# A change to a kernel

A Trainium2 kernel in raw Bass. Each change is traced through the code before it is run; then its result is given, and at the end why.

## The inputs

From the reference program:

~~~python
D_MODEL = 1024
BATCH = 1
SEQ = 512
DEPTH = 2
MIX_WIDTH = D_MODEL
MLA_HEADS = 8
MLA_NOPE_DIM = 64
MLA_ROPE_DIM = 32
MLA_V_DIM = 64
MLA_Q_LORA = 384
MLA_KV_LORA = 256
MLA_WIDTH = MLA_HEADS * MLA_V_DIM
ROPE_THETA = 10000.0
Q_BLOCK = 128
CONV_CH = MIX_WIDTH - MLA_WIDTH
CONV_GROUPS = 8
CONV_K = 31
IN_COLS = MLA_Q_LORA + MLA_KV_LORA + MLA_ROPE_DIM + 2 * CONV_CH
D_FF = 2816
FFN_CONV_K = 3
EPS = 1e-6
N_MIXERS = 2
N_SSD_LAYERS = (DEPTH + 1) // 2
N_HGRN_LAYERS = DEPTH // 2
SSD_EXPAND = 2
SSD_D_INNER = SSD_EXPAND * D_MODEL
SSD_HEAD_DIM = 64
SSD_N_HEADS = SSD_D_INNER // SSD_HEAD_DIM
SSD_N_GROUPS = 4
SSD_HEADS_PER_GROUP = SSD_N_HEADS // SSD_N_GROUPS
SSD_D_STATE = 128
SSD_CONV_WIDTH = 4
SSD_CHUNK = 128
SSD_BC_DIM = SSD_N_GROUPS * SSD_D_STATE
SSD_CONV_DIM = SSD_D_INNER + 2 * SSD_BC_DIM
SSD_IN_DIM = SSD_D_INNER + SSD_CONV_DIM + SSD_N_HEADS
HGRN_EXPAND = 128
HGRN_N_HEADS = D_MODEL // HGRN_EXPAND
HGRN_HEAD_V = D_MODEL // HGRN_N_HEADS
def setup_inputs(seed=0):
    out = dict(first_inputs(seed))
    for name, value in second_inputs(seed + 1).items():
        if name != "x":
            out[name + "_2"] = value
    return out
def setup_inputs(seed=0):
    import zlib
    import numpy as np
    out = dict(_drawn_inputs(seed))
    spreads = {}
    factors = {'g_mix': 8.0,
     'g_q': 8.0,
     'g_kv': 8.0,
     'b_dw_conv': 4.575,
     'g_conv_ln': 8.0,
     'b_conv_ln': 8.0,
     'g_ffn': 4.776,
     'b_dw_ffn': 4.981,
     'g_final': 2.945,
     'ssd_conv_b_2': 6.57,
     'ssd_d_2': 8.0,
     'ssd_norm_w_2': 8.0,
     'hgrn_norm_w_2': 8.0}
    for name, (base, spread) in spreads.items():
        noise = np.random.default_rng([zlib.crc32(name.encode()), seed]).standard_normal(out[name].shape)
        drawn = base * np.exp(spread * noise) if base else spread * noise
        out[name] = __import__('jax').numpy.asarray(drawn.astype(out[name].dtype))
    for name, factor in factors.items():
        out[name] = (out[name] * factor).astype(out[name].dtype)
    return out
~~~

## The kernel

This version passes the check below. Parts that the changes do not touch are left out, as marked.

~~~python
import math
from contextlib import ExitStack
import numpy as np
import concourse.bass as bass
from concourse import mybir
F32 = mybir.dt.float32
F32R = mybir.dt.float32r
I32 = mybir.dt.int32
U8 = mybir.dt.uint8
ALU = mybir.AluOpType
ACT = mybir.ActivationFunctionType
AX = mybir.AxisListType.X
P = 128
S = 512
TT = S // P
D = 1024
KD = D // P
DEPTH = 2
HEADS, NOPE, ROPE, VDIM = 8, 64, 32, 64
QK = NOPE + ROPE
Q_LORA, KV_LORA = 384, 256
KQ, KKV = Q_LORA // P, KV_LORA // P
CONV_CH, CONV_K = 512, 31
CT = CONV_CH // P
CPAD = CONV_K // 2
D_FF = 2816
FT = D_FF // P
# ... lines 28 to 30 left out
BLK = 8 * P
R = 4
GN = 0
PL = GN + 8 * (DEPTH + 1)
L_GQ, L_GKV = 0, KQ
L_CW = L_GKV + KKV
L_CB = L_CW + CT * CONV_K
# ... lines 38 to 40 left out
L_FW = L_GF + KD
L_FB = L_FW + 2 * FT * 3
LPC = L_FB + 2 * FT
# ... lines 44 to 47 left out
GROUPS, SH, HD, STATE, SCONV = 4, 32, 64, 128, 4
# ... lines 49 to 70 left out
IN_ORDER = ["a0", "g0", "a1", "g1", "kv0", "kv1", "q0", "q1", "q2", "kr", "a2", "g2", "a3", "g3"]
T_KV, T_Q, T_KR = 4, 6, 9
# ... lines 73 to 78 stand in the diff
O_UQ = O_KV + W_KV
O_WO = O_UQ + W_UQ
O_UP = O_WO + W_O
O_DN = O_UP + W_UP
assert LBLK % R == 0 and O_UP % R == 0 and O_WO % R == 0
# ... lines 84 to 90 left out
B_PG = [B_ML[0] + 2 * F2, 0]
# ... lines 92 to 95 left out
NBLK = NB1 + B_PG[1] + 10
# ... lines 97 to 114 left out
def program(nc, xT, wts, prm_d, pos_d, ident_d, tri_d, lev_d, pT, out):
    es = ExitStack()
    with es:
        def sem(name):
            return es.enter_context(nc.semaphore(name))
        top = [16512]
        def at(name, shape, dt=F32, off=None):
            size = int(np.prod(shape[1:])) * mybir.dt.size(dt)
            if off is None:
                off = top[0]
                top[0] += (size + 31) // 32 * 32
            return nc.alloc_sbuf_tensor_at(name, shape, dt, offset=off), off
        w_raw, _ = at("w_raw", [P, R, BLK])
        w_hi, _ = at("w_hi", [P, R, BLK], F32R)
        w_lo, _ = at("w_lo", [P, R, BLK], F32R)
        xres, _ = at("xres", [P, KD, S])
        x_hi, o_xhi = at("x_hi", [P, KD, S], F32R)
        x_lo, o_xlo = at("x_lo", [P, KD, S], F32R)
        ident, _ = at("ident", [P, P])
        ones, _ = at("ones", [P, P])
        rope_cs, _ = at("rope_cs", [P, S])
        rstd, _ = at("rstd", [P, S])
        root, o_root = at("root", [P, S])
        ssum, o_ssum = at("ssum", [P, S])
        sq, o_sq = at("sq", [P, 2, S])
        prm, _ = at("prm", [P, NPRM, 1])
        epsc, _ = at("epsc", [P, 1])
        pool_tick, _ = at("pool_tick", [P, 2])
        epsq, _ = at("epsq", [P, 1])
        negmax, _ = at("negmax", [P, 2, TT])
        rowinv, _ = at("rowinv", [P, TT])
        ones_r, o_onr = at("ones_r", [P, P], F32R)
        eps2, _ = at("eps2", [P, 1])
        lbt, _ = at("lbt", [P, 3, HH])
        big = top[0]
        v_sb, _ = at("v_sb", [P, TT, HEADS, VW], F32, o_xhi)
        o_sb, _ = at("o_sb", [P, 2, TT, P], F32, o_xhi + TT * HEADS * VW * 4)
        p_t, _ = at("p_t", [P, 2, TT, S], F32, o_xlo)
        k_hi, _ = at("k_hi", [P, HEADS, S], F32R)
        k_lo, _ = at("k_lo", [P, HEADS, S], F32R)
        upad, _ = at("upad", [P, CT, S + 2 * CPAD])
        yconv, o_yc = at("yconv", [P, CT, S])
        u_hi, o_uhi = at("u_hi", [P, CT, S], F32R)
        u_lo, _ = at("u_lo", [P, CT, S], F32R)
        kvf, _ = at("kvf", [P, KKV, S], F32, o_uhi)
# ... lines 160 to 168 stand in the diff
        g_sb, _ = at("g_sb", [P, S], F32, o_qhi + 2048)
        sg_sb, _ = at("sg_sb", [P, S], F32, o_qhi + 4096)
        qf, _ = at("qf", [P, S])
        wtmp, _ = at("wtmp", [P, S], F32, o_yc + 3 * 2048)
        krlo, _ = at("krlo", [P, S], F32R, o_qhi + 6144)
        mixer_end = top[0]
        top[0] = big
        f_hi, _ = at("f_hi", [P, FT, S], F32R)
        f_lo, _ = at("f_lo", [P, FT, S], F32R)
        xn, _ = at("xn", [P, 2, S])
        yz0, _ = at("yz0", [P, 2, S], F32, o_sq)
        yz1, _ = at("yz1", [P, 1, S])
        yz2, _ = at("yz2", [P, 1, S], F32, o_ssum)
        yz = [(yz0[:, 0, :], yz0[:, 1, :]), (yz1[:, 0, :], yz2[:, 0, :])]
        sgz, _ = at("sgz", [P, S], F32, o_root)
# ... lines 184 to 187 left out
        yt, _ = at("yt", [P, 2, S])
        bT, _ = at("bT", [P, S])
        cT, _ = at("cT", [P, S])
        xs, _ = at("xs", [P, GT, S])
        zt, _ = at("zt", [P, GT, S])
        xdt, _ = at("xdt", [P, TT, GT * P])
        cb, _ = at("cb", [P, CW])
        seg, _ = at("seg", [P, 2, CW])
        ysq, _ = at("ysq", [P, GT, S])
        cs, _ = at("cs", [P, S])
        csT, _ = at("csT", [P, TT, SH])
        dtT, _ = at("dtT", [P, TT, SH])
        sel, _ = at("sel", [P, 2 * GH])
        aex, _ = at("aex", [P, 1])
        tri, _ = at("tri", [P, P], F32, o_onr)
        ginv, _ = at("ginv", [P, S], F32, o_root + 2048)
        ssd_end = top[0]
        dtw = [at(f"dtw{i}", [P, S], F32, o_y + (8 + i) * 2048)[0] for i in range(8)]
        y2_hi, _ = at("y2_hi", [P, 8, S], F32R, o_work)
        y2_lo, _ = at("y2_lo", [P, 8, S], F32R, o_work + 16384)
        top[0] = big
        a_hi, _ = at("a_hi", [P, HF, S], F32R)
        a_lo, _ = at("a_lo", [P, HF, S], F32R)
        rl, _ = at("rl", [P, 2, S])
        sqf, _ = at("sqf", [P, 2, S])
        pf, _ = at("pf", [P, KP, S])
        p_hi, _ = at("p_hi", [P, KP, S], F32R)
        p_lo, _ = at("p_lo", [P, KP, S], F32R)
        sgp, _ = at("sgp", [P, 2, S])
        mlp_end = top[0]
        top[0] = big
        o_hi, _ = at("o_hi", [P, HH, S], F32R)
        o_lo, _ = at("o_lo", [P, HH, S], F32R)
        qT, _ = at("qT", [P, S])
        sk, _ = at("sk", [P, S])
        kw, _ = at("kw", [P, 2, S])
        qw, _ = at("qw", [P, 2, S])
        fch, _ = at("fch", [P, 2, 2 * S])
        vT, _ = at("vT", [P, S])
        vt, _ = at("vt", [P, TT, P])
        sgh, _ = at("sgh", [P, 2, S])
        dg, _ = at("dg", [P, TT, P])
        offd, _ = at("offd", [P, 2, 384])
        osq, _ = at("osq", [P, S])
        ov, _ = at("ov", [P, S])
        rn, _ = at("rn", [P, S])
        lev, _ = at("lev", [P, DIAG, P], I32)
# ... lines 235 to 237 left out
        ps = [es.enter_context(nc.psum_tensor(f"ps{i}", [P, S], F32)) for i in range(8)]
        s_x, s_prm, s_id = sem("s_x"), sem("s_prm"), sem("s_id")
        w_loaded = [sem(f"w_loaded{i}") for i in range(R)]
        w_rounded = [sem(f"w_rounded{i}") for i in range(R)]
        w_split = [sem(f"w_split{i}") for i in range(R)]
        w_used = [sem(f"w_used{i}") for i in range(R)]
        acc_ready = sem("acc_ready")
        acc_free = [sem(f"acc_free{i}") for i in range(4)]
# ... lines 246 to 250 left out
        sum_ready = sem("sum_ready")
# ... lines 252 to 254 left out
        rope_ready, ang_ready = sem("rope_ready"), sem("ang_ready")
        kvf_ready, kvn_ready, kv_round, kv_split = sem("kvf_ready"), sem("kvn_ready"), sem("kv_round"), sem("kv_split")
# ... lines 257 to 268 stand in the diff
                                                         sem("sgz_ready"))
        f_ready, f_round, f_split = sem("f_ready"), sem("f_round"), sem("f_split")
# ... lines 271 to 297 left out
        def _(sp):
# ... lines 299 to 302 left out
            for s in range(R):
                sp.dma_start(w_raw[:, s, :], wts[s]).then_inc(w_loaded[s], 16)
            with sp.Fori(1, NBLK // R) as i:
                for s in range(R):
                    sp.wait_ge(w_split[s], i)
                    sp.dma_start(w_raw[:, s, :], wts[i * R + s]).then_inc(w_loaded[s], 16)
            for s in range(NBLK % R):
                sp.wait_ge(w_split[s], NBLK // R)
                sp.dma_start(w_raw[:, s, :], wts[NBLK // R * R + s]).then_inc(w_loaded[s], 16)
            sp.wait_ge(out_ready, KD)
            sp.dma_start(out.rearrange("(t p) s -> p t s", p=P), xres[:, :, :]).then_inc(s_out, 16)
# ... lines 314 to 336 stand in the diff
                s = n[1] % R
                pe.wait_ge(w_split[s], n[0] + (n[1] // R + 1))
                return s
            passed = [R - 1]
            def three(out, whi, wlo, xhi, xlo, first, last):
                mm = nc.tensor.matmul(out, whi, xhi, start=first, stop=False)
                if passed:
                    mm.then_inc(w_used[passed.pop(0)], 1)
                mm = nc.tensor.matmul(out, whi, xlo, start=False, stop=False)
                if passed:
                    mm.then_inc(w_used[passed.pop(0)], 1)
                return nc.tensor.matmul(out, wlo, xhi, start=False, stop=last)
            uses = [0] * 4
            def bank(b, base):
                pe.wait_ge(acc_free[b], base + uses[b])
                uses[b] += 1
            def stat(out, l, k):
# ... lines 354 to 360 stand in the diff
            pe.wait_ge(s_id, 16)
            with pe.Fori(0, DEPTH) as l:
                lb = l * (LBLK // R)
                for t in range(W_IN):
# ... lines 365 to 367 left out
                    for kt in range(KD):
                        if t == 0:
                            pe.wait_ge(x_split, l * 2 * KD + (kt + 1))
                        mm = three(ps[b][:, :], w_hi[:, s, kt * P:(kt + 1) * P], w_lo[:, s, kt * P:(kt + 1) * P],
                                   x_hi[:, kt, :], x_lo[:, kt, :], kt == 0, kt == KD - 1)
                    mm.then_inc(acc_ready, 1)
# ... lines 374 to 391 stand in the diff
                    bank(0, l * BU[0] + 1)
                    s = block_in((lb, O_UQ + h // 2))
                    for kt in range(KQ):
                        c = (h % 2) * Q_LORA + kt * P
                        mm = three(ps[0][:, :], w_hi[:, s, c:c + P], w_lo[:, s, c:c + P],
                                   cq_hi[:, kt, :], cq_lo[:, kt, :], kt == 0, kt == KQ - 1)
                    mm.then_inc(acc_ready, 1)
# ... lines 399 to 411 stand in the diff
                    n = 4 * h + qt
                    if qt == 0:
                        pe.wait_ge(q_round, l * HEADS + (h + 1))
                    if n == 0:
                        for b in (1, 2):
                            pe.wait_ge(acc_free[b], l * BU[b] + 1 + uses[b])
                        pe.wait_ge(k_split, l * HEADS + HEADS)
                        pe.wait_ge(kr_split, l * 2 + 2)
                    if n >= 2:
                        pe.wait_ge(max_ready, l * 32 + (n - 1))
# ... lines 422 to 454 stand in the diff
                    for qt in range(TT):
                        mm = nc.tensor.transpose(ps[0][:, qt * P:(qt + 1) * P], o_sb[:, p % 2, qt, :], ident[:, :])
                    mm.then_inc(ot_done, 1)
                pe.wait_ge(cq_split, l * KQ + KQ)
                query(0)
# ... lines 460 to 464 left out
                coarse(0, 2)
                values(3)
                passed += [s0, s1]
                coarse(0, 3)
# ... lines 469 to 493 stand in the diff
                                else:
                                    pe.wait_ge(u_split, l * CT + (kt + 1))
                            c = ((m - m0) * 4 + kt) * P
                            yh, yl = (u_hi[:, kt, :], u_lo[:, kt, :]) if half else (k_hi[:, 2 * kt, :], k_lo[:, 2 * kt, :])
                            mm = three(ps[b][:, :], w_hi[:, s, c:c + P], w_lo[:, s, c:c + P], yh, yl,
# ... lines 499 to 595 left out
            with pe.Fori(0, GROUPS // 2) as i:
                for j in range(2):
# ... lines 598 to 620 left out
                    for r in range(GH):
# ... lines 622 to 626 left out
                        pr, r0 = r // 2, (r % 2) * HD
# ... lines 628 to 770 left out
        def _(act):
# ... lines 772 to 776 left out
            NSQ = KKV + KQ + CT + 2 * KD
# ... lines 778 to 787 left out
            with act.Fori(0, DEPTH) as l:
                lq = l * NSQ + KD
                lr = l * 5
                pc = l * LPC + PL
                def sqrt(bank, k, n, widen=1):
                    act.wait_ge(stat_ready, l * 6 + (k + (2 if k >= 3 else 1)))
                    act.wait_ge(root_used, lr + (k + 1))
                    nc.scalar.activation(root[:, :], bank, ACT.Sqrt, bias=(epsc if widen == 1 else epsq)[:, :],
                                         scale=widen / n).then_inc(root_ready, 1)
                sqrt(ps[4][:, :], 0, D)
                def sigmoid(c):
                    act.wait_ge(gate_ready, l * CT + (c + 1))
                    nc.scalar.activation(sg_sb[:, :], g_sb[:, :], ACT.Sigmoid).then_inc(sig_ready, 1)
                sigmoid(0)
                sigmoid(1)
                for i in range(KKV):
                    act.wait_ge(kvf_ready, l * KKV + (i + 1))
                    square(i, lq + i, kvf[:, i, :])
                sqrt(ps[4][:, :], 1, KV_LORA)
                act.wait_ge(kvn_ready, l * KKV + KKV)
                for i in range(KKV):
                    nc.scalar.activation(kv_hi[:, i, :], kvf[:, i, :], ACT.Copy).then_inc(kv_round, 1)
# ... lines 810 to 844 stand in the diff
                        act.wait_ge(pv_done, l * HEADS + (h - 1))
# ... lines 846 to 855 stand in the diff
                nc.scalar.activation(k_hi[:, HEADS - 2, :], ps[0][:, :], ACT.Copy).then_inc(o_round, 1)
                for c in range(CT):
                    act.wait_ge(yc_ready, l * CT + (c + 1))
                    square(c, lq + (KKV + KQ + c), yconv[:, c, :])
                sqrt(ps[7][:, :], 3, CONV_CH)
                for c in range(CT):
                    act.wait_ge(ln_ready, l * CT + (c + 1))
                    nc.scalar.activation(yconv[:, c, :], yconv[:, c, :], ACT.Silu,
                                         bias=prm[:, pc + (L_LB + c), :]).then_inc(u_ready, 1)
                    act.wait_ge(u_ready, l * CT + (c + 1))
# ... lines 866 to 876 left out
                for i in range(FT):
                    for z in range(2):
# ... lines 879 to 882 left out
                        nc.scalar.activation(yz[i % 2][z], ps[2 * (i % 2) + z][:, :], ACT.Identity,
                                             bias=prm[:, pc + (L_FB + f), :],
                                             scale=prm[:, pc + (L_FW + 1 + f * 3), :]).then_inc(y0_ready, 1)
# ... lines 886 to 979 left out
            def query(h):
                act.wait_ge(acc_ready, X_H + 4 * h + 2)
                if h:
                    act.wait_ge(hd_done, h)
                AC.activation(qT[:, :], ps[1][:, :], ACT.Copy).then_inc(q2_ready, 1)
# ... lines 985 to 1026 left out
        def _(dve):
# ... lines 1028 to 1032 left out
            def add_square(i, last, n, sums):
                dve.drain()
                dve.wait_ge(x_sq, n + 1)
                if i == 0:
                    if not (isinstance(sums, int) and sums == 0):
                        dve.wait_ge(stat_ready, sums)
                    ins = V.tensor_copy(ssum[:, :], sq[:, i % 2, :])
                else:
                    ins = V.tensor_tensor(ssum[:, :], ssum[:, :], sq[:, i % 2, :], ALU.add)
                ins.then_inc(sq_used, 1)
                if last:
                    dve.drain().then_inc(sum_ready, 1)
            NSQ = KKV + KQ + CT + 2 * KD
# ... lines 1046 to 1091 left out
            with dve.Fori(0, DEPTH) as l:
                la = l * A_ALL
                lq = l * NSQ + KD
                pc = l * LPC + PL
# ... lines 1096 to 1100 left out
                    V.reciprocal(rstd[:, :], root[:, :]).then_inc(root_used, 1)
                    dve.drain()
# ... lines 1103 to 1172 stand in the diff
                V.tensor_tensor(a_sb[64:96, :], ps[b][96:128, :], wtmp[96:128, :], ALU.mult)
                V.tensor_tensor(qf[96:128, :], ps[b][96:128, :], wtmp[96:128, :], ALU.mult)
# ... lines 1175 to 1207 stand in the diff
                    V.tensor_tensor(qf[:, :], ps[0][:, :], rope_cs[:, :], ALU.mult).then_inc(qf_ready, 1)
                    dve.drain().then_inc(acc_free[0], 1)
                def query_split(h):
                    dve.wait_ge(q_round, l * HEADS + (h + 1))
                    V.tensor_tensor(q_lo[:, h % 2, :], qf[:, :], q_hi[:, h % 2, :].bitcast(F32),
                                    ALU.subtract).then_inc(q_split, 1)
                def row_max(h, qt):
# ... lines 1215 to 1226 stand in the diff
                    V.reciprocal(rowinv[:, :].unsqueeze(2), o[:, :, VDIM:])
                    dve.drain()
                    V.tensor_tensor(o_sb[:, h // 2 % 2, :, (h % 2) * VDIM:(h % 2 + 1) * VDIM], o[:, :, 0:VDIM],
                                    rowinv[:, :].unsqueeze(2).to_broadcast([P, TT, VDIM]), ALU.mult).then_inc(o_read, 1)
                def o_lo_part(p):
                    dve.wait_ge(o_round, l * 4 + (p + 1))
                    V.tensor_tensor(k_lo[:, 2 * p, :], ps[0][:, :], k_hi[:, 2 * p, :].bitcast(F32),
# ... lines 1234 to 1276 stand in the diff
                for c in range(CT):
                    V.scalar_tensor_tensor(yconv[:, c, :], ps[6][:, :], -1.0 / CONV_CH, yconv[:, c, :], ALU.mult,
                                           ALU.add).then_inc(yc_ready, 1)
                for c in range(CT):
# ... lines 1281 to 1636 left out
    stream, prm = [], []
# ... lines 1638 to 1704 left out
    return np.ascontiguousarray(np.concatenate(stream)), np.ascontiguousarray(np.concatenate(prm, axis=1))
# ... lines 1706 to 1725 left out
    ins = {k: np.asarray(v) for k, v in inputs.items()}
    stream, prm = lay_out(ins)
# ... lines 1728 to 1743 left out
~~~

## The check

Each version is built for the chip and then run in the instruction-level simulator with its race detector on. The run must end, and the outputs must be finite and agree with the reference within bounds. A version can fail by a data race, a semaphore race, a deadlock, NaN or inf, wrong values, a read of memory that it has not written, or a refusal by the build. The simulator fills memory that was never written with NaN and refuses most reads of bytes that still belong to an earlier tile.

## Change 1, to the kernel above

~~~diff
--- before.py
+++ after.py
@@ -73,6 +73,11 @@
 W_O_ORDER = [(0, 0), (0, 2), (0, 4), (1, 0), (1, 2), (1, 4), (0, 6), (1, 6)]
 W_O_BANK = [0, 1, 2, 3, 4, 5, 0, 1]
 VW = VDIM + 1
+K_BANK = [2, 3, 0, 1]
+POOL_CH = 1
+CONV_BY_DVE = [0, 2, 3]
+POOL_TAPS = {10: 1, 11: 1, 12: 1, 13: 1, 15: 2, 16: 10, 17: 6, 18: 4, 19: 5}
+M0 = 272
 W_IN, W_KV, W_UQ, W_O, W_UP, W_DN = 14, 2, 4, 8, 2 * FT, 24
 LBLK = W_IN + W_KV + W_UQ + W_O + W_UP + W_DN
 O_KV = W_IN
@@ -160,9 +165,10 @@
         cqf, _ = at("cqf", [P, KQ, S], F32, o_uhi + 2 * 2048)
         cq_hi, _ = at("cq_hi", [P, KQ, S], F32R)
         cq_lo, _ = at("cq_lo", [P, KQ, S], F32R)
-        kv_hi, o_kvh = at("kv_hi", [P, KKV, S], F32R)
+        kv_hi, _ = at("kv_hi", [P, KKV, S], F32R)
         kv_lo, _ = at("kv_lo", [P, KKV, S], F32R)
-        mrow, _ = at("mrow", [P, 2, S], F32R, o_kvh)
+        mrow, _ = at("mrow", [P, 2, S], F32R, o_uhi)
+        ptmp, _ = at("ptmp", [P, 2, S], F32, o_uhi + 10240)
         q_hi, o_qhi = at("q_hi", [P, 2, S], F32R)
         q_lo, _ = at("q_lo", [P, 2, S], F32R)
         a_sb, _ = at("a_sb", [P, S], F32, o_qhi)
@@ -257,12 +263,14 @@
         cqf_ready, cqn_ready, cq_round, cq_split = sem("cqf_ready"), sem("cqn_ready"), sem("cq_round"), sem("cq_split")
         gate_ready, sig_ready = sem("gate_ready"), sem("sig_ready")
         kr_ready, kr_round, krlo_ready, kr_split = sem("kr_ready"), sem("kr_round"), sem("krlo_ready"), sem("kr_split")
+        mrow_zero = sem("mrow_zero")
         v_ready, v_ones, k_round, k_split = sem("v_ready"), sem("v_ones"), sem("k_round"), sem("k_split")
         qf_ready, q_round, q_split = sem("qf_ready"), sem("q_round"), sem("q_split")
         top_done, max_ready, mt_done, shift_ready = sem("top_done"), sem("max_ready"), sem("mt_done"), sem("shift_ready")
         sc_ready, exp_done, pv_done, o_read = sem("sc_ready"), sem("exp_done"), sem("pv_done"), sem("o_read")
         ot_done, o_round, o_split = sem("ot_done"), sem("o_round"), sem("o_split")
         tap = sem("tap")
+        u1_ready, ptap, pconv_done = sem("u1_ready"), sem("ptap"), sem("pconv_done")
         yc_ready, yc_sq, ln_ready, u_ready, u_round, u_split = (sem("yc_ready"), sem("yc_sq"), sem("ln_ready"),
                                                                  sem("u_ready"), sem("u_round"), sem("u_split"))
         xn_ready, y0_ready, side, yg_ready, sgz_ready = (sem("xn_ready"), sem("y0_ready"), sem("side"), sem("yg_ready"),
@@ -314,23 +322,50 @@
             sp.wait_ge(s_out, 16)
         @block.gpsimd
         def _(pool):
-            def split(s, n):
-                pool.wait_ge(w_loaded[s], n * 16 + 16)
-                nc.gpsimd.tensor_tensor(pool_tick[:, 1:2], pool_tick[:, 0:1], pool_tick[:, 0:1], ALU.add)
+            def split(n):
+                s, i = n % R, n // R
+                pool.wait_ge(w_loaded[s], i * 16 + 16)
+                if i:
+                    pool.wait_ge(w_used[s], i + s // (R - 1))
                 nc.gpsimd.tensor_scalar(w_hi[:, s, :], w_raw[:, s, :], 1.0, 0.0, ALU.mult, ALU.add).then_inc(w_rounded[s], 1)
-                pool.wait_ge(w_rounded[s], n + 1)
+                pool.wait_ge(w_rounded[s], i + 1)
                 nc.gpsimd.tensor_tensor(w_lo[:, s, :], w_raw[:, s, :], w_hi[:, s, :].bitcast(F32),
                                         ALU.subtract).then_inc(w_split[s], 1)
+            def conv_steps(l):
+                c, pc, done = POOL_CH, l * LPC + PL, l * (2 * CONV_K - 2)
+                y1 = yconv[:, c, :]
+                def scaled(k):
+                    w = prm[:, pc + L_CW + c * CONV_K + k, :]
+                    if k == 0:
+                        pool.wait_ge(u1_ready, l + 1)
+                        ins = nc.gpsimd.tensor_scalar(y1, upad[:, c, k:k + S], w, prm[:, pc + L_CB + c, :], ALU.mult, ALU.add)
+                    else:
+                        if k >= 3:
+                            pool.wait_ge(ptap, done + 2 * k - 2)
+                        ins = nc.gpsimd.tensor_scalar(ptmp[:, k % 2, :], upad[:, c, k:k + S], w, None, ALU.mult)
+                    ins.then_inc(ptap, 1)
+                def added(k):
+                    pool.wait_ge(ptap, done + 2 * k)
+                    nc.gpsimd.tensor_tensor(y1, y1, ptmp[:, k % 2, :],
+                                            ALU.add).then_inc(ptap if k < CONV_K - 1 else pconv_done, 1)
+                scaled(0)
+                scaled(1)
+                yield
+                for k in range(2, CONV_K):
+                    scaled(k)
+                    added(k - 1)
+                    yield
+                added(CONV_K - 1)
+                yield
             pool.wait_ge(tick_ready, 1)
-            for s in range(R):
-                split(s, 0)
-            with pool.Fori(1, NBLK // R) as i:
-                for s in range(R):
-                    pool.wait_ge(w_used[s], i + s // (R - 1))
-                    split(s, i)
-            for s in range(NBLK % R):
-                pool.wait_ge(w_used[s], NBLK // R + s // (R - 1))
-                split(s, NBLK // R)
+            for l in range(DEPTH):
+                steps = conv_steps(l)
+                for n in range(LBLK):
+                    split(l * LBLK + n)
+                    for _ in range(POOL_TAPS.get(n, 0)):
+                        next(steps)
+            for n in range(DEPTH * LBLK, NBLK):
+                split(n)
         @block.tensor
         def _(pe):
             def block_in(n):
@@ -354,7 +389,7 @@
                 pe.wait_ge(sum_ready, l * 6 + (k + 1))
                 nc.tensor.matmul(out, ones[:, :], ssum[:, :], start=True, stop=True).then_inc(stat_ready, 1)
             BU = [0, 0, 0, 0]
-            for n in ([t % 4 for t in range(W_IN)] + list(range(HEADS // 2)) + [0] * (2 * HEADS + HEADS // 2)
+            for n in ([t % 4 for t in range(W_IN)] + K_BANK + [0] * (HEADS + HEADS // 2)
                       + [b for b in W_O_BANK if b < 4] + [m % 4 for m in range(KD + 2 * FT)]):
                 BU[n] += 1
             pe.wait_ge(ang_ready, 2)
@@ -374,18 +409,18 @@
                     passed.append(s)
                     if t == 0:
                         stat(ps[4][:, :], l, 0)
-                    if t == 7:
+                    if t == 6:
                         pe.wait_ge(root_ready, l * 5 + 1)
                         stat(ps[4][:, :], l, 1)
-                    if t == 11:
+                    if t == T_KR:
                         pe.wait_ge(root_ready, l * 5 + 2)
                         stat(ps[4][:, :], l, 2)
                 s0, s1 = block_in((lb, O_KV)), block_in((lb, O_KV + 1))
                 pe.wait_ge(kv_split, l * KKV + KKV)
-                for i in range(HEADS // 2):
-                    bank(i, l * BU[i] + 1)
+                for i, b in enumerate(K_BANK):
+                    bank(b, l * BU[b] + 1)
                     for kt, s in ((0, s0), (1, s1)):
-                        mm = three(ps[i][:, :], w_hi[:, s, i * P:(i + 1) * P], w_lo[:, s, i * P:(i + 1) * P],
+                        mm = three(ps[b][:, :], w_hi[:, s, i * P:(i + 1) * P], w_lo[:, s, i * P:(i + 1) * P],
                                    kv_hi[:, kt, :], kv_lo[:, kt, :], kt == 0, kt == KKV - 1)
                     mm.then_inc(acc_ready, 1)
                 def query(h):
@@ -399,13 +434,13 @@
                     if h % 2:
                         passed.append(s)
                 def values(tt):
-                    if tt == 0:
+                    if tt == 1:
                         pe.wait_ge(acc_free[3], l * BU[3] + 1 + uses[3])
                     if tt >= 2:
                         pe.wait_ge(v_ready, l * TT + tt - 1)
                     for kt, s in ((0, s0), (1, s1)):
                         c = slice(tt * P, (tt + 1) * P)
-                        mm = three(ps[3 + tt % 2][:, :], kv_hi[:, kt, c], kv_lo[:, kt, c], w_hi[:, s, S:], w_lo[:, s, S:],
+                        mm = three(ps[4 - tt % 2][:, :], kv_hi[:, kt, c], kv_lo[:, kt, c], w_hi[:, s, S:], w_lo[:, s, S:],
                                    kt == 0, kt == KKV - 1)
                     mm.then_inc(sc_ready, 1)
                 def coarse(h, qt):
@@ -422,33 +457,33 @@
                     nc.tensor.matmul(ps[1 + n % 2][:, :], q_hi[:, h % 2, qt * P:(qt + 1) * P], k_hi[:, h, :],
                                      start=True, stop=True).then_inc(top_done, 1)
                 def max_row(h):
-                    bank(0, l * BU[0] + 1)
                     pe.wait_ge(max_ready, l * 32 + (4 * h + 4))
-                    nc.tensor.transpose(ps[0][0:TT, 0:P], negmax[:, h % 2, :], ident[:, :]).then_inc(mt_done, 1)
+                    nc.tensor.transpose(ps[5][0:TT, M0:M0 + P], negmax[:, h % 2, :], ident[:, :]).then_inc(mt_done, 1)
                 def scores(h, kt):
                     n = 4 * h + kt
                     if kt == 0:
                         pe.wait_ge(q_split, l * HEADS + (h + 1))
                         pe.wait_ge(shift_ready, l * HEADS + (h + 1))
                     if n < 2:
-                        pe.wait_ge(v_ready, l * TT + 3 + n)
+                        pe.wait_ge(v_ready, l * TT + TT - n)
                     else:
                         pe.wait_ge(exp_done, l * 32 + (n - 1))
                     c = slice(kt * P, (kt + 1) * P)
                     out = ps[3 + kt % 2][:, :]
                     three(out, k_hi[:, h, c], k_lo[:, h, c], q_hi[:, h % 2, :], q_lo[:, h % 2, :], True, False)
-                    nc.tensor.matmul(out, ones_r[0:TT, :], mrow[0:TT, h % 2, :], start=False, stop=True).then_inc(sc_ready, 1)
-                def weighted(h):
-                    pe.wait_ge(exp_done, l * 32 + (4 * h + 4))
-                    if h == 0:
-                        pe.wait_ge(v_ones, l + 1)
-                    else:
-                        pe.wait_ge(o_read, l * HEADS + h)
-                    for qt in range(TT):
-                        for kt in range(TT):
-                            mm = nc.tensor.matmul(ps[5][:, qt * VW:(qt + 1) * VW], p_t[:, h % 2, kt, qt * P:(qt + 1) * P],
-                                                  v_sb[:, kt, h, :], start=kt == 0, stop=kt == TT - 1)
-                    mm.then_inc(pv_done, 1)
+                    nc.tensor.matmul(out, ones_r[:, :], mrow[:, h % 2, :], start=False, stop=True).then_inc(sc_ready, 1)
+                def weighted(h, qt):
+                    if qt == 0:
+                        pe.wait_ge(exp_done, l * 32 + (4 * h + 4))
+                        if h == 0:
+                            pe.wait_ge(v_ones, l + 1)
+                        else:
+                            pe.wait_ge(o_read, l * HEADS + h)
+                    for kt in range(TT):
+                        mm = nc.tensor.matmul(ps[5][:, qt * VW:(qt + 1) * VW], p_t[:, h % 2, kt, qt * P:(qt + 1) * P],
+                                              v_sb[:, kt, h, :], start=kt == 0, stop=kt == TT - 1)
+                    if qt == TT - 1:
+                        mm.then_inc(pv_done, 1)
                 def turned(p):
                     bank(0, l * BU[0] + 1)
                     pe.wait_ge(o_read, l * HEADS + 2 * p + 2)
@@ -469,25 +504,36 @@
                 query(1)
                 max_row(0)
                 for h in range(HEADS):
+                    ahead = iter([(h + 1, qt) for qt in range(TT)] if h + 1 < HEADS else [])
                     for kt in range(TT):
                         scores(h, kt)
-                        if h + 1 < HEADS:
-                            coarse(h + 1, kt)
+                        if kt:
+                            for c in [next(ahead, None)]:
+                                if c:
+                                    coarse(*c)
+                        if h:
+                            weighted(h - 1, kt)
+                        if kt == 0 or not h:
+                            for c in [next(ahead, None)]:
+                                if c:
+                                    coarse(*c)
+                        if kt == 1 and h >= 3 and h % 2:
+                            turned(h // 2 - 1)
+                    if h + 1 < HEADS:
+                        max_row(h + 1)
                     if h + 2 < HEADS:
                         query(h + 2)
-                    if h + 1 < HEADS:
-                        max_row(h + 1)
-                    weighted(h)
-                    if h >= 2 and h % 2 == 0:
-                        turned(h // 2 - 1)
+                for qt in range(TT):
+                    weighted(HEADS - 1, qt)
                 turned(HEADS // 2 - 1)
                 for n, (half, m0) in enumerate(W_O_ORDER):
                     s = block_in((lb, O_WO + n))
-                    for m in (m0, m0 + 1):
+                    ring = range(3) if n == 0 else range(4)
+                    for m, kts in [(m0, ring), (m0 + 1, ring)] + ([(m0, range(3, 4)), (m0 + 1, range(3, 4))] if n == 0 else []):
                         b = W_O_BANK[m]
-                        if half == 0 and b < 4:
+                        if half == 0 and kts[0] == 0 and b < 4:
                             bank(b, l * BU[b] + 1)
-                        for kt in range(4):
+                        for kt in kts:
                             if m == 0:
                                 if half == 0:
                                     pe.wait_ge(o_split, l * 4 + (kt + 1))
@@ -810,35 +856,43 @@
                 for i in range(KQ):
                     act.wait_ge(cqf_ready, l * KQ + (i + 1))
                     square(i, lq + (KKV + i), cqf[:, i, :])
+                sqrt(ps[4][:, :], 2, Q_LORA, QK)
                 act.wait_ge(kr_ready, l + 1)
                 nc.scalar.activation(k_hi[64:128, :, :], qf[64:128, :].unsqueeze(1).to_broadcast([64, HEADS, S]),
                                      ACT.Copy).then_inc(kr_round, 1)
+                act.wait_ge(cqn_ready, l * KQ + KQ)
+                for i in range(KQ):
+                    nc.scalar.activation(cq_hi[:, i, :], cqf[:, i, :], ACT.Copy).then_inc(cq_round, 1)
                 act.wait_ge(krlo_ready, l + 1)
                 for i in range(2):
                     nc.scalar.activation(k_lo[64:128, 4 * i:4 * i + 4, :],
                                          krlo[64:128, :].bitcast(F32).unsqueeze(1).to_broadcast([64, 4, S]),
                                          ACT.Copy).then_inc(kr_split, 1)
-                sqrt(ps[4][:, :], 2, Q_LORA, QK)
-                act.wait_ge(cqn_ready, l * KQ + KQ)
-                for i in range(KQ):
-                    nc.scalar.activation(cq_hi[:, i, :], cqf[:, i, :], ACT.Copy).then_inc(cq_round, 1)
                 sigmoid(2)
                 sigmoid(3)
                 for h in range(HEADS):
                     r0 = (h % 2) * 64
                     act.wait_ge(acc_ready, l * A_ALL + (A_K + h // 2 + 1))
-                    nc.scalar.activation(k_hi[0:64, h, :], ps[h // 2][r0:r0 + 64, :], ACT.Copy).then_inc(k_round, 1)
+                    nc.scalar.activation(k_hi[0:64, h, :], ps[K_BANK[h // 2]][r0:r0 + 64, :], ACT.Copy).then_inc(k_round, 1)
                 def query_round(h):
                     act.wait_ge(qf_ready, l * HEADS + (h + 1))
                     nc.scalar.activation(q_hi[:, h % 2, :], qf[:, :], ACT.Copy).then_inc(q_round, 1)
                 def values(tt):
                     act.wait_ge(sc_ready, l * 36 + (tt + 1))
-                    nc.scalar.activation(v_sb[:, tt, :, 0:VDIM], ps[3 + tt % 2][:, :].rearrange("p (h d) -> p h d", h=HEADS),
+                    nc.scalar.activation(v_sb[:, tt, :, 0:VDIM], ps[4 - tt % 2][:, :].rearrange("p (h d) -> p h d", h=HEADS),
                                          ACT.Copy).then_inc(v_ready, 1)
+                def shift(h):
+                    act.wait_ge(mt_done, l * HEADS + (h + 1))
+                    for qt in range(TT):
+                        ins = nc.scalar.activation(mrow[0:TT, h % 2, qt * P:(qt + 1) * P], ps[5][0:TT, M0:M0 + P], ACT.Copy,
+                                                   scale=ident[0:TT, qt:qt + 1])
+                    ins.then_inc(shift_ready, 1)
                 values(0)
                 query_round(0)
                 for tt in range(1, TT):
                     values(tt)
+                act.wait_ge(mrow_zero, l + 1)
+                shift(0)
                 query_round(1)
                 for h in range(HEADS):
                     if h >= 2:
@@ -846,10 +900,12 @@
                     for kt in range(TT):
                         act.wait_ge(sc_ready, l * 36 + (TT + 4 * h + kt + 1))
                         nc.scalar.activation(p_t[:, h % 2, kt, :], ps[3 + kt % 2][:, :], ACT.Exp).then_inc(exp_done, 1)
-                        if kt == 0 and h >= 3 and h % 2:
+                        if kt == 2 and h >= 3 and h % 2:
                             p = h // 2 - 1
                             act.wait_ge(ot_done, l * 4 + (p + 1))
                             nc.scalar.activation(k_hi[:, 2 * p, :], ps[0][:, :], ACT.Copy).then_inc(o_round, 1)
+                    if h + 1 < HEADS:
+                        shift(h + 1)
                     if h + 2 < HEADS:
                         query_round(h + 2)
                 act.wait_ge(ot_done, l * 4 + 4)
@@ -1103,70 +1159,90 @@
                 def evacuate(dst, t):
                     acc(A_IN + t)
                     return V.tensor_tensor(dst, ps[t % 4][:, :], rstd[:, :], ALU.mult)
-                ntap = [0]
-                def taps(pairs):
-                    for _ in range(pairs):
-                        pair, k = divmod(ntap[0] // 2, CONV_K)
-                        if pair >= CT // 2:
+                nstep = [0]
+                PER = CONV_K + 1
+                def conv(n):
+                    for _ in range(n):
+                        i, k = divmod(nstep[0], PER)
+                        if i == len(CONV_BY_DVE):
                             return
-                        for c in (2 * pair, 2 * pair + 1):
-                            acc6 = ps[6 + c % 2][:, :]
-                            if ntap[0] >= 2:
-                                dve.wait_ge(tap, l * CT * CONV_K + (ntap[0] - 1))
-                            if k == 0:
-                                ins = V.tensor_scalar(acc6, upad[:, c, k:k + S], prm[:, pc + (L_CW + c * CONV_K), :],
-                                                      prm[:, pc + (L_CB + c), :], ALU.mult, ALU.add)
-                            else:
-                                ins = V.scalar_tensor_tensor(acc6 if k < CONV_K - 1 else yconv[:, c, :], upad[:, c, k:k + S],
-                                                             prm[:, pc + (L_CW + c * CONV_K + k), :], acc6,
-                                                             ALU.mult, ALU.add)
-                            ins.then_inc(tap, 1)
-                            ntap[0] += 1
+                        c = CONV_BY_DVE[i]
+                        done = l * PER * len(CONV_BY_DVE) + nstep[0]
+                        a, w = ps[6 + k % 2][:, :], prm[:, pc + (L_CW + c * CONV_K + k), :] if k < CONV_K else None
+                        if k == 0:
+                            ins = V.tensor_scalar(a, upad[:, c, k:k + S], w, prm[:, pc + (L_CB + c), :], ALU.mult, ALU.add)
+                        elif k == 1:
+                            ins = V.tensor_scalar(a, upad[:, c, k:k + S], w, None, ALU.mult)
+                        elif k < CONV_K:
+                            dve.wait_ge(tap, done - 1)
+                            ins = V.scalar_tensor_tensor(a if k < CONV_K - 1 else yconv[:, c, :], upad[:, c, k:k + S], w, a,
+                                                         ALU.mult, ALU.add)
+                        else:
+                            dve.wait_ge(tap, done)
+                            ins = V.tensor_tensor(yconv[:, c, :], yconv[:, c, :], a, ALU.add)
+                        ins.then_inc(tap, 1)
+                        nstep[0] += 1
                 def gated(c):
                     dve.wait_ge(sig_ready, l * CT + (c + 1))
                     V.tensor_tensor(upad[:, c, CPAD:CPAD + S], a_sb[:, :], sg_sb[:, :], ALU.mult)
-                    dve.drain()
-                def pre_gate(c, t):
+                    if c == POOL_CH:
+                        dve.drain().then_inc(u1_ready, 1)
+                    else:
+                        dve.drain()
+                def gate_a(c, t):
                     evacuate(a_sb[:, :], t).then_inc(acc_free[t % 4], 1)
-                    ins = evacuate(g_sb[:, :], t + 1)
-                    ins.then_inc(gate_ready, 1)
-                    dve.drain().then_inc(acc_free[(t + 1) % 4], 1)
+                def gate_g(c, t):
+                    evacuate(g_sb[:, :], t).then_inc(gate_ready, 1)
+                    dve.drain().then_inc(acc_free[t % 4], 1)
                 dve.drain()
                 V.memset(upad[:, :, 0:CPAD], 0.0)
                 V.memset(upad[:, :, CPAD + S:], 0.0)
                 inverse(0)
                 V.tensor_tensor(wtmp[64:128, :], rope_cs[64:128, :], rstd[64:128, :], ALU.mult)
                 dve.drain()
-                pre_gate(0, 0)
+                gate_a(0, 0)
+                gate_g(0, 1)
                 gated(0)
-                pre_gate(1, 2)
+                conv(1)
+                gate_a(1, 2)
+                conv(7)
+                gate_g(1, 3)
+                conv(1)
                 gated(1)
-                taps(3)
+                conv(4)
+                def kv_in(i):
+                    evacuate(kvf[:, i, :], T_KV + i).then_inc(kvf_ready, 1)
+                    dve.drain().then_inc(acc_free[(T_KV + i) % 4], 1)
+                kv_in(0)
+                conv(5)
+                kv_in(1)
                 for i in range(KKV):
-                    ins = evacuate(kvf[:, i, :], T_KV + i)
-                    ins.then_inc(kvf_ready, 1)
-                    dve.drain().then_inc(acc_free[(T_KV + i) % 4], 1)
-                for i in range(KKV):
+                    conv(1)
                     add_square(i, i == KKV - 1, lq + i, l * 6 + 1)
-                taps(2)
+                def q_in(i):
+                    evacuate(cqf[:, i, :], T_Q + i).then_inc(cqf_ready, 1)
+                    dve.drain().then_inc(acc_free[(T_Q + i) % 4], 1)
+                conv(4)
+                q_in(0)
                 dve.wait_ge(root_ready, l * 5 + 2)
                 V.reciprocal(qf[:, :], root[:, :]).then_inc(root_used, 1)
                 dve.drain()
                 for i in range(KKV):
                     V.scalar_tensor_tensor(kvf[:, i, :], kvf[:, i, :], prm[:, pc + (L_GKV + i), :], qf[:, :], ALU.mult,
                                            ALU.mult).then_inc(kvn_ready, 1)
-                taps(1)
+                q_in(1)
                 for i in range(KKV):
                     dve.wait_ge(kv_round, l * KKV + (i + 1))
                     V.tensor_tensor(kv_lo[:, i, :], kvf[:, i, :], kv_hi[:, i, :].bitcast(F32), ALU.subtract).then_inc(kv_split, 1)
-                for i in range(KQ):
-                    ins = evacuate(cqf[:, i, :], T_Q + i)
-                    ins.then_inc(cqf_ready, 1)
-                    dve.drain().then_inc(acc_free[(T_Q + i) % 4], 1)
-                    taps(1)
-                    add_square(i, i == KQ - 1, lq + (KKV + i), l * 6 + 2)
-                    taps(2 if i < KQ - 1 else 1)
                 dve.drain()
+                V.memset(mrow[:, :, :].bitcast(F32), 0.0).then_inc(mrow_zero, 1)
+                for i in range(2):
+                    add_square(i, False, lq + (KKV + i), l * 6 + 2)
+                conv(1)
+                q_in(2)
+                conv(1)
+                add_square(2, True, lq + (KKV + 2), l * 6 + 2)
+                conv(3)
                 acc(A_IN + T_KR)
                 b = T_KR % 4
                 V.tensor_tensor(qf[64:96, :], ps[b][64:96, :], wtmp[64:96, :], ALU.mult)
@@ -1175,33 +1251,36 @@
                 V.tensor_tensor(a_sb[96:128, :], ps[b][64:96, :], wtmp[64:96, :], ALU.mult).then_inc(acc_free[b], 1)
                 dve.drain()
                 V.tensor_tensor(qf[64:128, :], qf[64:128, :], a_sb[64:128, :], ALU.add).then_inc(kr_ready, 1)
-                taps(3)
-                dve.wait_ge(kr_round, l + 1)
-                V.tensor_tensor(krlo[64:128, :], qf[64:128, :], k_hi[64:128, 0, :].bitcast(F32), ALU.subtract).then_inc(krlo_ready, 1)
-                pre_gate(2, 10)
-                taps(1)
+                conv(1)
                 dve.wait_ge(root_ready, l * 5 + 3)
                 V.reciprocal(wtmp[:, :], root[:, :]).then_inc(root_used, 1)
                 dve.drain()
                 for i in range(KQ):
                     V.scalar_tensor_tensor(cqf[:, i, :], cqf[:, i, :], prm[:, pc + (L_GQ + i), :], wtmp[:, :], ALU.mult,
                                            ALU.mult).then_inc(cqn_ready, 1)
-                taps(1)
+                gate_a(2, 10)
+                dve.wait_ge(kr_round, l + 1)
+                V.tensor_tensor(krlo[64:128, :], qf[64:128, :], k_hi[64:128, 0, :].bitcast(F32), ALU.subtract).then_inc(krlo_ready, 1)
                 for i in range(KQ):
                     dve.wait_ge(cq_round, l * KQ + (i + 1))
                     V.tensor_tensor(cq_lo[:, i, :], cqf[:, i, :], cq_hi[:, i, :].bitcast(F32), ALU.subtract).then_inc(cq_split, 1)
+                gate_g(2, 11)
+                conv(2)
                 gated(2)
-                pre_gate(3, 12)
+                conv(1)
+                gate_a(3, 12)
+                conv(4)
+                gate_g(3, 13)
                 V.memset(v_sb[:, :, :, VDIM:], 1.0).then_inc(v_ones, 1)
-                taps(3)
+                conv(2)
                 gated(3)
                 for h in range(HEADS):
                     dve.wait_ge(k_round, l * HEADS + (h + 1))
-                    r0 = (h % 2) * 64
-                    ins = V.tensor_tensor(k_lo[0:64, h, :], ps[h // 2][r0:r0 + 64, :], k_hi[0:64, h, :].bitcast(F32), ALU.subtract)
+                    r0, b = (h % 2) * 64, K_BANK[h // 2]
+                    ins = V.tensor_tensor(k_lo[0:64, h, :], ps[b][r0:r0 + 64, :], k_hi[0:64, h, :].bitcast(F32), ALU.subtract)
                     ins.then_inc(k_split, 1)
                     if h % 2:
-                        dve.drain().then_inc(acc_free[h // 2], 1)
+                        dve.drain().then_inc(acc_free[b], 1)
                 def query(h):
                     dve.drain()
                     acc(A_Q + h)
@@ -1215,12 +1294,6 @@
                     n = 4 * h + qt
                     dve.wait_ge(top_done, l * 32 + (n + 1))
                     V.tensor_reduce(negmax[:, h % 2, qt:qt + 1], ps[1 + n % 2][:, :], AX, ALU.max, negate=True).then_inc(max_ready, 1)
-                def shift(h):
-                    dve.wait_ge(mt_done, l * HEADS + (h + 1))
-                    V.tensor_tensor(mrow[0:TT, h % 2, :].rearrange("p (t q) -> p t q", t=TT),
-                                    ps[0][0:TT, 0:P].unsqueeze(1).to_broadcast([TT, TT, P]),
-                                    ident[0:TT, 0:TT].unsqueeze(2).to_broadcast([TT, TT, P]), ALU.mult).then_inc(shift_ready, 1)
-                    dve.drain().then_inc(acc_free[0], 1)
                 def o_part(h):
                     dve.wait_ge(pv_done, l * HEADS + (h + 1))
                     o = ps[5][:, 0:TT * VW].rearrange("p (t c) -> p t c", t=TT)
@@ -1234,43 +1307,43 @@
                                     ALU.subtract).then_inc(o_split, 1)
                     dve.drain().then_inc(acc_free[0], 1)
                 query(0)
-                taps(1)
+                conv(2)
                 query_split(0)
                 for qt in range(TT):
                     row_max(0, qt)
+                conv(1)
                 query(1)
-                shift(0)
+                conv(2)
                 query_split(1)
                 for h in range(HEADS):
                     if h + 1 < HEADS:
                         for qt in range(TT):
                             row_max(h + 1, qt)
-                            if qt == 1 and h:
-                                o_part(h - 1)
-                            if qt < 3:
-                                taps(1)
-                            if qt == 2 and h >= 3 and h % 2:
-                                o_lo_part(h // 2 - 1)
+                            conv(1)
+                        if h >= 3 and h % 2:
+                            o_lo_part(h // 2 - 1)
+                        conv(3)
+                        if h:
+                            o_part(h - 1)
+                        if h + 2 < HEADS:
+                            query(h + 2)
+                            conv(2)
+                            query_split(h + 2)
                     else:
+                        conv(1)
+                        o_lo_part(h // 2 - 1)
+                        conv(3)
                         o_part(h - 1)
-                        taps(2)
-                        o_lo_part(h // 2 - 1)
-                        taps(CONV_K * 2)
-                        assert ntap[0] == CT * CONV_K
+                        conv(PER * 3)
+                        assert nstep[0] == PER * len(CONV_BY_DVE)
                         dve.drain()
                         dve.wait_ge(stat_ready, l * 6 + 3)
-                        V.tensor_tensor(ssum[:, :], yconv[:, 0, :], yconv[:, 1, :], ALU.add)
+                        V.tensor_tensor(ssum[:, :], yconv[:, 0, :], yconv[:, 2, :], ALU.add)
                         dve.drain()
-                        V.tensor_tensor(ssum[:, :], ssum[:, :], yconv[:, 2, :], ALU.add)
+                        V.tensor_tensor(ssum[:, :], ssum[:, :], yconv[:, 3, :], ALU.add)
                         dve.drain()
-                        V.tensor_tensor(ssum[:, :], ssum[:, :], yconv[:, 3, :], ALU.add).then_inc(sum_ready, 1)
-                    if h + 2 < HEADS:
-                        query(h + 2)
-                    if h + 1 < HEADS:
-                        taps(1)
-                        shift(h + 1)
-                    if h + 2 < HEADS:
-                        query_split(h + 2)
+                        dve.wait_ge(pconv_done, l + 1)
+                        V.tensor_tensor(ssum[:, :], ssum[:, :], yconv[:, 1, :], ALU.add).then_inc(sum_ready, 1)
                 o_part(HEADS - 1)
                 o_lo_part(HEADS // 2 - 1)
                 dve.wait_ge(stat_ready, l * 6 + 4)
~~~

### Trace

1. Hunks in order.
- Constants: `K_BANK`, `POOL_CH`, `CONV_BY_DVE`, `POOL_TAPS`, `M0`.
- Buffers: `mrow` moves from `o_kvh` to `o_uhi`; `ptmp` sits at `o_uhi + 10240`.
- Semaphores: `mrow_zero`, `u1_ready`, `ptap`, `pconv_done`.
- GpSimd: the weight split is unrolled, the tick add is removed, and the convolution of channel tile 1 is added.
- PE: bank counts, stat points t = 6 and 9, K banks, value banks 4/3, the max transpose into `ps[5]`, a full-partition `mrow` matmul, `weighted` in quarters, a new head loop, and the first W_O block in two parts.
- ACT: reordered `cq` work, and `shift` moved here.
- DVE: new convolution schedule, memset of `mrow`, `shift` removed, `o_part` moved.

2. GpSimd weights. For block n, s = n % 4 and i = n // 4. The waits are `w_loaded[s]` at 16i+16, `w_used[s]` at i + s//3, and `w_rounded[s]` at i+1. These are the old values. LBLK = 14+2+4+8+44+24 = 96. The tick add wrote only `pool_tick`, so removing it removes no wait.

3. GpSimd convolution counts. `POOL_TAPS` sums to 4+2+10+6+4+5 = 31, and the generator yields 1+29+1 = 31. The order of `ptap` is s0=1, s1=2, s2=3, a1=4, s3=5, a2=6. `scaled(3)` waits for 4, so a1 has released `ptmp[1]`. `added(2)` waits for 4, so both s2 (3) and a1 (4) are finished. At the end `added(30)` waits for 60; s30 is 59 and a29 is 60. The per-layer base `2 * CONV_K - 2` = 60 agrees.

4. Does `ptmp` overlap live data? `kvf` takes bytes 0..4095 from `o_uhi`, `cqf` 4096..10239, and `ptmp` 10240..14335, inside `u_lo`. `u_lo` follows the layer norm, which follows `dve.wait_ge(pconv_done, l + 1)`. The first GpSimd step waits for `u1_ready`, raised by a drain after `gated(1)`. In layer 1 that also puts it after the FFN's readers.

5. `mrow` over `kvf`: the memset follows both `kv_round` waits, the two `kv_lo` subtractions and a drain, so the readers are gone. ACT waits for `mrow_zero` before `shift(0)`. Rows 4..127 are therefore zeros when `ones_r[:, :]` meets `mrow`. How `ones_r` is filled is left out. `shift(h+1)` rewrites the slot read by scores of h-1; `max_row(h+1)` follows those on PE, where matmuls complete in order.

6. DVE convolution. Each of three channel tiles takes 32 steps. k = 0 and 1 start `ps[6]` and `ps[7]`; k = 2..30 waits for all but the newest step; k = 31 waits for every earlier step and adds `ps[7]`. The total of 96 matches `PER * 3`. `yconv[:, 3]`, which is also `wtmp`, is first written at step 94, after the last use of `wtmp`.

7. Bank counts. After t = 13 the K tiles take banks 2, 3, 0, 1, once each. Bank 0 then has 8 queries and 4 `turned`, 12 in all, matching `HEADS + HEADS // 2`. DVE frees it in `query` and `o_lo_part`, also 12. W_O calls `bank` only where `kts[0] == 0`, once per m whose bank is below 4.

8. Values: tt = 0..3 go to ps4, ps3, ps4, ps3. Scores n=0 on ps3 wait for `v_ready` 4 (tt=3), and n=1 on ps4 for 3 (tt=2). `values(0)` on ps4 comes after `cq_split`, hence after the third root was read.

9. Deadlock in the input part? The stat at t=6 needs kv0 and kv1 (t=4, 5), evacuated before `q_in(0)`. The stat at t=9 needs q2 (t=8), added before `acc(A_IN + T_KR)`. ACT takes kr_hi, cq_hi, then krlo; DVE gives `kr_ready`, `cqn_ready`, `krlo_ready` in that order. No cycle.

10. Deadlock in the head loop? At h=3, `turned(0)` needs `o_read` 2, given by `o_part(1)` in DVE's trip 2. `query(5)` needs bank 0 from `o_lo_part(0)`, which DVE reaches before its `query(5)`. At h=7, `turned(2)` needs heads 4 and 5, finished in trip 6. This closes.

11. `ps[5]` now holds two things. `weighted` writes columns 0..259 (4 × 65), and `max_row` writes `ps[5][0:TT, M0:M0 + P]`, columns 272..399 on partitions 0..3. No byte overlaps. Could the transpose's flag clear break an accumulation? Each quarter runs its four matmuls inside one call, so no group is open when `max_row` is issued.

12. Is the transpose ordered with DVE's read of the same bank? Take h=2. PE runs `weighted(1, 3)`, which raises `pv_done` to 2, then `max_row(3)`, whose only wait is `max_ready` ≥ 16. DVE in trip 2 does `row_max(3, 0..3)`, reaching 16, then `conv(1)` and `conv(3)`, and only then `o_part(1)`. That call waits for `pv_done` 2 and reads `ps[5]` twice, on all 128 partitions. The increment releasing `max_row(3)` thus comes before `o_part(1)`; the wait on `o_read` stands in `weighted(2, 0)`, later on PE. Nothing orders PE's write of bank 5, quadrant 0, with DVE's read of it.

13. The ACT side has the same gap. `shift(3)` waits for `mt_done` 4 and reads `ps[5][0:4, 272:400]` four times; `o_part(1)` may be reading `ps[5]` then. Neither waits for the other. The Trainium skill's PSUM page says any two different engines among TensorE, ScalarE and VectorE collide in one bank and 32-partition quadrant, even at disjoint columns and even read against read, so guards must go by bank and quadrant.

14. Was there such a guard before? The old `max_row` used `ps[0]` behind `bank(0, l * BU[0] + 1)`, and `shift` ran on DVE with a drain raising `acc_free[0]`. That pair is removed and nothing replaces it for bank 5. K rounding also shares a bank between ACT and DVE, but at partitions 64..127 against 0..63, different quadrants.

15. Does any wait close it from the other side? `scores(h+1, 0)` waits for `shift_ready`, which orders the ACT reads before the next `weighted`. It does not order `o_part(h-1)` with `max_row(h+1)` or `shift(h+1)`. The gap recurs for h = 1..6 in both layers.

16. Weighing: counts, lifetimes and waits elsewhere agree, and the numbers should be right if every access lands. The one fault found is the unordered sharing of bank 5, quadrant 0, first possible at h=1 between `max_row(2)` or `shift(2)` and `o_part(0)`. `pv_done` is raised just before the transpose on PE, so it does not cover it. The forecast is a PSUM bank conflict; the remaining doubt is whether disjoint columns are accepted by the check.

Verdict before the run: it fails with a data race (chance of passing: 42 in 100).

### Result

The version failed with a data race.

~~~text
PsumBankConflict: PSUM bank conflict (core 0): DVE READ(ps5) and the earlier PE WRITE(ps5) both use PSUM bank 5, partitions 0-31, and nothing orders them: the earlier instruction is PE instruction #477 and engine DVE is only synchronized with PE instructions through #476.
Prior Instruction I-3335 :  PE Matmult wait:S[max_ready]>=R[PE_tmp_3332] out=[dt.float32@ps5_set+272:[[512, 4], [1, 128]]] in=[dt.float32@ident_55_set:[[128, 128], [1, 128]], dt.float32@negmax_66_set:[[8, 128], [1, 4]]] start_tensor_calc=True stop_tensor_calc=True is_transpose=True tile_size=(128, 32) tile_position=(0, 0)  update:S[mt_done]++1
Current Instruction I-14385 : DVE Reciprocal wait:S[pv_done]>=R[DVE_tmp_14066] out=[dt.float32@rowinv_67_set:[[4, 128], [1, 4]]] in=[dt.float32@ps5_set+64:[[512, 128], [65, 4]]] 
~~~

## Trying a fix

Steps 12 and 13 found it: the PE transpose at `ps5_set+272`, instruction #477, is unordered with DVE's reciprocal of `ps5`. A repair can hold `max_row(h)` for `o_read` of head h-2; that wait also puts ACT's `shift` behind `o_part`.

~~~diff
--- before.py
+++ after.py
@@ -458,4 +458,6 @@
                                      start=True, stop=True).then_inc(top_done, 1)
                 def max_row(h):
+                    if h >= 2:
+                        pe.wait_ge(o_read, l * HEADS + (h - 1))
                     pe.wait_ge(max_ready, l * 32 + (4 * h + 4))
                     nc.tensor.transpose(ps[5][0:TT, M0:M0 + P], negmax[:, h % 2, :], ident[:, :]).then_inc(mt_done, 1)
~~~

`o_part(h-2)` now finishes both reads before the transpose, and `shift(h)` follows through `mt_done`. The next `weighted` follows `shift_ready` through `scores`, so ACT is also ahead of the next `o_part`. No cycle appears: in trip h DVE reaches `o_part(h-1)` needing only `coarse`, `turned` and `weighted`, all issued before `max_row(h+1)`. Counts stay unchanged. The remaining risk is a different fault that this one hid in the long reordering. Chance of passing: 80 in 100.

The patched version failed with a data race.

~~~text
RaceCondition: Single-core race (core 0)
WRITE(ps7) without proper synchronization with prior op READ(ps7) which is DVE instruction #183, but this WRITE is only synchronized with DVE instructions through #182.
Prior Instruction I-14443 : DVE TensorTensor wait:S[tap]>=R[DVE_tmp_14440] out=[dt.float32@yconv_77_set+1024:[[2048, 128], [1, 512]]] in=[dt.float32@yconv_77_set+1024:[[2048, 128], [1, 512]], dt.float32@ps7_set:[[512, 128], [1, 512]]] op=AluOpType.add  update:S[tap]++1
[cut]
~~~

### A second try, on top of the first

The first fault is gone, and the run shows a second one that it hid. Instruction #183 on DVE is the `tensor_tensor` at `yconv_77_set+1024`, channel tile 2, so it is step k = 31 of `conv`, and it reads `ps7`. The rest of the message is cut; the unordered write to `ps7` is likely step k = 1 of tile 3. That branch, `elif k == 1`, has no wait. One tile takes 32 steps, so the next k = 1 comes two steps after the read, and only k = 0 stands between. The first crossing, after step 32, is covered by the drain in `gated(2)`; the second has none. A repair can make k = 1 wait for all steps but the newest: `done - 1` counts the old k = 31. Step k = 0 needs nothing, as k = 31 waited for the reader of `ps6`.

~~~diff
--- before.py
+++ after.py
@@ -1175,4 +1175,5 @@
                             ins = V.tensor_scalar(a, upad[:, c, k:k + S], w, prm[:, pc + (L_CB + c), :], ALU.mult, ALU.add)
                         elif k == 1:
+                            dve.wait_ge(tap, done - 1)
                             ins = V.tensor_scalar(a, upad[:, c, k:k + S], w, None, ALU.mult)
                         elif k < CONV_K:
~~~

At k = 1 of tile 3, `done` is 65 within the layer, so the wait asks for 64, which includes the read of `ps7`. Step k = 0 stays uncounted, as the newest step does at every k from 2 to 30. For the first tile the wait asks for the layer's base, already reached, so it cannot deadlock. No count changes. A further fault later in the layer, or wrong values, remains possible because the run stopped here. Chance of passing: 82 in 100.

The patched version passed the check.

The run confirms both waits together; the `o_read` wait alone met the second race, and the patched version was not run on a chip. Both are cures. The first gives up the overlap of `o_part(h-1)` with the transpose, `shift(h+1)` and `query(h+2)`; the second adds a wait that the first tile does not need. The first forecast's "needing only `coarse`, `turned` and `weighted`" is false: `o_lo_part` waits for `o_round`, hence also for `scores(h, 2)`. That call too is issued before `max_row(h+1)`, so there is still no cycle.

## Why change 1 failed

The deciding rule, from the Trainium skill's PSUM page and applied by the check, counts bank and 32-partition quadrant, not bytes; disjoint columns give no protection. Before the change the transpose used `ps[0]` behind `bank(0, ...)`, and one engine, DVE, did both `shift` and `o_part`, so those two reads could not meet.

A chip would be harmed when the accesses overlap: the page reports `PSUM_COLLISION` and wrong read data for such pairs.

The second fault has another rule: on DVE, program order alone does not order a write after an earlier read of the same bytes for the check. A drain, or a wait that cannot pass before the reader has completed, must stand between. Harm on a chip is not shown for this one: the Trainium skill's VectorE page measured stale data for a read right after a write, and one intervening DVE operation removed it; here the write follows the read, with k = 0 between them. The old `taps` waited at every step from its third on, first taps of the second pair of tiles included. The rewrite kept the wait only for k ≥ 2.

The trace in hindsight. The forecast was right about the first failure. Step 12 decided it, and step 16 named `max_row(2)` against `o_part(0)`. Steps 6 and 16 passed over the second gap, and step 16's "waits elsewhere agree" is false because of it. Step 6 lists the waits from k = 2 on, but does not ask what protects `ps[7]` when the next tile starts; the second message names the read at the end of channel tile 2 and is cut before it names the write. That the write is k = 1 of tile 3 is inferred from the code, and the patched version bears it out by passing with a wait at k = 1. Step k = 0 needs none.

Recounted: `max_ready` 16 for `max_row(3)`, `pv_done` 2, 4 × 65 = 260 columns, trips h = 1..6. The `conv` calls before `gated(2)` add up to 32 steps, so its drain falls exactly between the first and second tile; no drain falls so between the second and third.

Step 8 rests partly on left-out lines, since the place of `values(0)` on PE is not printed. Step 5 leaves the filling of `ones_r` open.

The first result settles step 16's doubt: disjoint columns do not satisfy the check. No message reports the ACT conflict of step 13; in the patched version `shift` follows `o_part` through `mt_done`, and the next `weighted` follows `shift_ready`.

To carry over. When a small PSUM result moves into spare columns of a bank that another engine reads, check the waits both ways by bank and 32-partition quadrant. List the bank's former free/acquire pair that the move removes. When a loop over tiles reuses its accumulators, trace the first steps of the next tile against the last reads of the one before.
